# A change to a kernel

A Trainium2 kernel in raw Bass for eight cores. Each change is traced through the code before it is run; then its result is given, and at the end why.

## The inputs

From the reference program:

~~~python
D_MODEL = 1024
BATCH = 1
SEQ = 512
DEPTH = 2
N_MIXERS = 2
HEAD_DIM = 64
N_HEADS = D_MODEL // HEAD_DIM
DILATED_GROUPS = ((128, 1), (512, 4), (2048, 16))
N_GROUPS = len(DILATED_GROUPS)
ROPE_THETA = 500000.0
ROPE_DIM = HEAD_DIM // 4
BLK = 64
CONV_WIDTH = 3
FFN_HIDDEN = -(-8 * D_MODEL // (3 * 256)) * 256
NORM_EPS = 1e-6
NEG_INF = -1e30
kernel_name = "hybrid_dilated_attn_shortconv_adaln_encoder"
_drawn_inputs = setup_inputs
def setup_inputs(seed: int = 0) -> dict:
    key = jax.random.key(seed)
    ks = jax.random.split(key, 16)
    D, F = D_MODEL, FFN_HIDDEN
    n_a = (DEPTH + N_MIXERS - 1) // N_MIXERS
    n_b = DEPTH // N_MIXERS
    nrm = lambda k, shape, fan: jax.random.normal(k, shape, jnp.float32) * (fan ** -0.5)
    return {
        "x": jax.random.normal(ks[0], (BATCH, SEQ, D), jnp.float32),
        "c": jax.random.normal(ks[1], (BATCH, D), jnp.float32),
        "attn_w_qkv": nrm(ks[2], (n_a, D, N_GROUPS * 3 * D), D),
        "attn_w_o": nrm(ks[3], (n_a, D, D), D),
        "conv_w_in": nrm(ks[4], (n_b, D, 3 * D), D),
        "conv_w": nrm(ks[5], (n_b, CONV_WIDTH, D), CONV_WIDTH),
        "conv_w_out": nrm(ks[6], (n_b, D, D), D),
        "ada_w": nrm(ks[7], (DEPTH, D, 6 * D), D),
        "ada_b": 0.02 * jax.random.normal(ks[8], (DEPTH, 6 * D), jnp.float32),
        "norm_mix_g": 1.0 + 0.02 * jax.random.normal(ks[9], (DEPTH, D), jnp.float32),
        "norm_ffn_g": 1.0 + 0.02 * jax.random.normal(ks[10], (DEPTH, D), jnp.float32),
        "ffn_w_in": nrm(ks[11], (DEPTH, D, 2 * F), D),
        "ffn_w_out": nrm(ks[12], (DEPTH, F, D), F),
        "final_g": 1.0 + 0.02 * jax.random.normal(ks[13], (D,), jnp.float32),
    }
def setup_inputs(seed=0):
    import zlib
    import numpy as np
    out = dict(_drawn_inputs(seed))
    spreads = {}
    factors = {'norm_ffn_g': 2.885, 'norm_mix_g': 3.16, 'final_g': 2.779}
    for name, (base, spread) in spreads.items():
        noise = np.random.default_rng([zlib.crc32(name.encode()), seed]).standard_normal(out[name].shape)
        drawn = base * np.exp(spread * noise) if base else spread * noise
        out[name] = __import__('jax').numpy.asarray(drawn.astype(out[name].dtype))
    for name, factor in factors.items():
        out[name] = (out[name] * factor).astype(out[name].dtype)
    return out
~~~

## The kernel

This version passes the check below. Parts that the changes do not touch are left out, as marked.

~~~python
from contextlib import ExitStack
import numpy as np
import concourse.bass as bass
from concourse import mybir
F32 = mybir.dt.float32
F32R = mybir.dt.float32r
ALU = mybir.AluOpType
ACT = mybir.ActivationFunctionType
AXIS = mybir.AxisListType
P = 128
CORES = 8
D = 1024
S = 512
KT = D // P
F = 2816
FT = F // P
DH = 64
HEADS = D // DH
GROUPS = 3
EPS = 1e-6
SCALE = DH ** -0.5
NEG = -1e30
OWN = S // CORES
T = OWN + 2
REACH = 64
W0 = T + 2 * REACH
KEYS = 2 * S + W0
GROUP_ORDER = (1, 2, 0)
KCOL = {1: 0, 2: S, 0: 2 * S}
KLEN = {1: S, 2: S, 0: W0}
VTILE = {1: 0, 2: 4, 0: 8}
VTILES = 10
DILATION = (1, 4, 16)
QUARTERS = 4
QF = D // QUARTERS
SLAB = KT * QF
HALF = D // 2
# ... lines 38 to 49 stand in the diff
KEY_TILES = tuple(("K", g, pair) for g in (1, 0, 2) for pair in (0, 1))
TILES = (("V", 1, (0, 1)), ("V", 1, (2, 3)), ("Q", 1, 0), ("V", 2, (0, 1)), ("V", 2, (2, 3)), ("Q", 2, 0), ("Q", 0, 0),
# ... lines 52 to 56 left out
SLABS_Q = len(SLAB_ORDER)
QKV_SLABS = QUARTERS * SLABS_Q
SLAB_ORDERS = (SLAB_ORDER,) * (QUARTERS - 1) + (SLAB_ORDER_LAST,)
ALL_TILES = TILES * (QUARTERS - 1) + TILES_LAST
QKV_TILES = len(ALL_TILES)
LAST_START = (QUARTERS - 1) * NT
WO = QKV_SLABS
PAIRS = FT // 2
# ... lines 65 to 70 left out
SLABS = FFN_OUT1 + PAIRS
# ... lines 72 to 76 left out
FILL_BANKS = 3
HT_BANK = (3, 6)
DOWN_BANK = 4
NORM_BANK = 6
# ... lines 81 to 112 stand in the diff
    what, g, _ = ALL_TILES[j]
    return quarter(j) * SLABS_Q + SLAB_ORDERS[quarter(j)].index((what[0], g))
# ... lines 115 to 120 left out
def buffers(first, order, more=None):
# ... lines 122 to 124 left out
    slots, before, uses, last, count = [], [], [], {}, {}
# ... lines 126 to 134 left out
        last[slot] = n
        count[slot] = count.get(slot, 0) + 1
# ... lines 137 to 140 left out
HI_SLOT, HI_BEFORE, _ = buffers(HI1, range(HI1 + HI2))
def chunk_buffers():
    slots, before, uses, last, count = [], [], [], {}, {}
    for c in range(JOBS * KT):
        slot = c % (ARING + 2 * len(HEAD_SLOTS)) if c < HEAD_CHUNKS else (c - HEAD_CHUNKS) % ARING
        slots.append(slot)
        before.append(last.get(slot))
        last[slot] = c
        count[slot] = count.get(slot, 0) + 1
# ... lines 150 to 168 stand in the diff
HEAD_AT = ((NT, NT + 2, NT + 3), (NT + 2, NT + 4, NT + 5), (NT + 4, NT + 6, NT + 7), (NT + 6, NT + 8, NT + 9))
HEAD_AT_3RD = ((NT, NT + 2, NT + 3), (NT + 2, NT + 4, NT + 5), (NT + 4, NT + 6, NT + 8), (NT + 6, NT + 8, NT + 9))
HEAD_AT_LAST = ((12, 14, 17), (14, 16, 17), (15, 17, 18), (16, 18, 19))
def head_slots():
    at = {"S": {}, "T": {}, "V": {}}
    for q, heads in enumerate((HEAD_AT,) * (QUARTERS - 2) + (HEAD_AT_3RD, HEAD_AT_LAST)):
        for i in range(4):
            for name, slot in zip("STV", heads[i]):
                at[name].setdefault(q * NT + slot, []).append(4 * q + i)
    return at
AT = head_slots()
# ... lines 180 to 186 stand in the diff
            j = max(j, last_tile(HI_BEFORE[n]))
# ... lines 188 to 204 stand in the diff
            t = nc.alloc_sbuf_tensor_at(name, shape, dt, offset=at[0])
            at[0] += (4 * int(np.prod(shape[1:])) + 63) // 64 * 64
            return t
        def sem(name):
            return ctx.enter_context(nc.semaphore(name))
# ... lines 210 to 218 left out
        v_at = at[0]
        V = sb("values", [P, 2, VTILES, QF])
        prob_at = at[0]
# ... lines 222 to 233 stand in the diff
        cosT = sb("cos", [P, S])
# ... lines 235 to 237 left out
        ropeB = sb("rope_b", [P, S])
# ... lines 239 to 254 stand in the diff
        std = sb("rms", [T, 1])
# ... lines 256 to 260 left out
        rden = sb("denom_inv", [P, 2])
# ... lines 262 to 276 stand in the diff
            wlo2.append(sb(f"w_lo_more{i}", [P, SLAB], F32R))
        at[0] = k_at
        xall = sb("x_all", [P, KT, S])
        at[0] = v_at
        sqall = sb("squares_all", [P, KT, S])
        at[0] = prob_at
        stdall = sb("rms_all", [P, 2, S])
        ones = sb("ones", [P, P])
        assert at[0] <= ada_at
        at[0] = h_at
# ... lines 287 to 291 left out
        at[0] = k_at
# ... lines 293 to 298 left out
        at[0] = v_at + 4 * VTILES * QF
# ... lines 300 to 304 left out
        at[0] = ctok_at = v_at + 4 * (VTILES * QF + SLAB)
# ... lines 306 to 308 left out
        at[0] = ctok_at
        gu_low = sb("gate_up_low", [T, HALF])
        at[0] = prob_at + 4 * SLAB
# ... lines 312 to 316 left out
        at[0] = ada_at
        Sb2 = sb("probs_last", [P, KEYS])
        ps = ctx.enter_context(nc.psum_tensor("ps", [P, 8, 512], F32))
        flat = ps[:, :, :].rearrange("p b n -> p (b n)")
        raw_in = [sem(f"raw_in{i}") for i in range(RING + RING_MORE)]
        ada_in = [sem(f"ada_in{i}") for i in range(ARING + 2 * len(HEAD_SLOTS))]
        x_in = [sem(f"x_in{i}") for i in range(4)]
        xown_in = sem("xown_in")
        small_in = sem("small_in")
        tables_in = sem("tables_in")
# ... lines 327 to 355 stand in the diff
        qk_ready = sem("qk_ready")
# ... lines 357 to 365 left out
        o_ready = sem("o_ready")
# ... lines 367 to 415 left out
        counts = {s_: 0 for s_ in ("x", "hid", "both", "cu", "b")}
        sems = {"x": x_read, "hid": hidtok_ready, "both": both_ready, "cu": cu_ready, "b": b_ready}
        fill_read = []
        for slabs in FILLS:
# ... lines 420 to 431 left out
            fill_read.append((sems[what], counts[what]))
        def hi(n, cols):
            i = HI_SLOT[n]
            return whi1[:, i, cols] if i < HI1 else whi2[:, i - HI1, cols]
        def lo(n, cols):
            i = RAW_SLOT[n]
            return wlo1[:, i, cols] if i < RING else wlo2[i - RING][:, cols]
# ... lines 439 to 453 stand in the diff
            i = ADA_SLOT[c]
            if i < ARING:
                return aring[:, i, :]
            slot, a = divmod(i - ARING, 2)
            return raw1[:, HEAD_SLOTS[slot], a * D:a * D + D]
# ... lines 459 to 464 left out
        def cols_of(i):
            return slice(HALF * i, HALF * i + HALF)
        ALL = slice(0, SLAB)
        WIDE, NARROW = slice(0, T), slice(0, OWN)
        block = ctx.enter_context(nc.Block())
        @block.sync
        def _(sp):
            def load_slab(n):
                slot = RAW_SLOT[n]
# ... lines 474 to 485 stand in the diff
                    sp.wait_ge(pv_done, HEADS)
                elif slot == RING + 4:
                    sp.wait_ge(pv_done, HEADS - 4)
                elif slot == RING + 5:
                    sp.wait_ge(tile_done, last_tile(FFN_IN1 - 1))
# ... lines 491 to 502 stand in the diff
                load_chunk(c)
            load_slab(0)
            load_slab(1)
            for dst, src in ((cosT, rope[0]), (sinT, rope[1]), (mask, masks), (idn, ident), (cw, convw), (edge, edges)):
                sp.dma_start(dst[:, :], src).then_inc(tables_in, 16)
            c = 0
            for n in range(2, SLABS):
# ... lines 510 to 513 left out
                if RAW_BEFORE[n] == QKV_SLABS - 1:
                    sp.dma_start(x[:, :], xown).then_inc(xown_in, 16)
            for i in range(2):
# ... lines 517 to 560 stand in the diff
            def highs(upto):
                for n in range(highs_done[0], min(upto + 1, SLABS)):
                    if HI_BEFORE[n] is not None:
                        act.wait_ge(tile_done, last_tile(HI_BEFORE[n]))
                    elif n >= HI1:
                        act.wait_ge(tile_done, QKV_TILES)
                    act.wait_ge(raw_in[RAW_SLOT[n]], 16 * RAW_USE[n])
                    if n < SLABS - 1:
                        nc.scalar.copy(hi(n, ALL), raw(n, ALL)).then_inc(hi_ready, 1)
                    else:
# ... lines 571 to 577 stand in the diff
                nc.scalar.activation(sqall[:, k, :], xall[:, k, :], ACT.Square).then_inc(sqall_ready, 1)
            act.wait_ge(setup, 1)
            act.wait_ge(ssqall_ready, 1)
            nc.scalar.activation(stdall[:, 0, :], ps[:, NORM_BANK, :], ACT.Sqrt, bias=eps[:, 0:1],
                                 scale=1.0 / D).then_inc(stdall_ready, 1)
            act.wait_ge(gain_ready, 1)
            for k in range(KT):
# ... lines 585 to 592 stand in the diff
            highs(1)
# ... lines 594 to 605 left out
            def take_o(hd):
                act.wait_ge(pv_done, hd + 1)
                pair = hd // 2
                nc.scalar.copy(a_in[:, pair, 0:T], ps[:, OBANK, pair % 2 * T:pair % 2 * T + T]).then_inc(o_hi, 1)
            def take_spread(v, i, bank):
                act.wait_ge(spread_done, 2 * v + i + 1)
                nc.scalar.copy(gate_rows(v, WIDE, cols_of(i)), ps[WIDE, bank, :]).then_inc(gb_ready, 1)
            def high_rotated(j, count):
                what, g, part = ALL_TILES[j]
                act.wait_ge(rotated, count)
                for hd in (0, 1):
                    if what == "QT":
                        src = ropeA[half(hd), 0:2 * GROUPS * T].rearrange("p (a n) -> p a n", a=2 * GROUPS)
                        for i in (hd, 1 - hd):
                            nc.scalar.copy(q_hi[half(i), hd, :, :], src).then_inc(qk_hi, 1)
# ... lines 621 to 633 stand in the diff
                    take_pt(hd)
                for hd in AT["S"].get(j, ()):
                    probs(hd)
                for hd in AT["V"].get(j, ()):
                    if hd % 2:
# ... lines 639 to 649 stand in the diff
                if j >= QKV_TILES:
                    continue
                what, g, part = ALL_TILES[j]
                e = quarter(j) % 2
# ... lines 654 to 662 stand in the diff
                        act.wait_ge(qk_ready, QK_QUARTER * quarter(j))
                    i = GROUP_ORDER.index(g)
                    nc.scalar.copy(qtok[:, i, :], ps[WIDE, j % 2, 0:QF]).then_inc(q_copied, 1)
                if what == "V":
                    act.wait_ge(tile_done, j + 1)
                    n = len(part)
                    src = ps[:, j % 2, 0:n * QF].rearrange("p (a n) -> p a n", a=n)
                    v0 = VTILE[g] + part[0]
                    if g:
                        nc.scalar.copy(V[:, e, v0:v0 + n, :], src).then_inc(v_ready, 1)
                    else:
                        nc.scalar.copy(V[:, e, v0, :], src[:, 0, :]).then_inc(v_ready, 1)
                        nc.scalar.copy(V[0:W0 - P, e, v0 + 1, :], src[0:W0 - P, 1, :]).then_inc(v_ready, 1)
# ... lines 676 to 687 left out
            def norm(i, rows, next_slab, table):
# ... lines 689 to 693 left out
                nc.scalar.activation(std[rows, :], ssq[rows, 2:3], ACT.Sqrt, bias=eps[rows, 0:1],
                                     scale=1.0 / D).then_inc(std_ready, 1)
# ... lines 696 to 744 left out
            def take_cu(i):
# ... lines 746 to 748 left out
                src = ps[:, HT_BANK[i % 2], 0:2 * T].rearrange("p (a n) -> p a n", a=2)
# ... lines 750 to 754 left out
            for i in range(QUARTERS):
# ... lines 756 to 760 left out
                nc.scalar.copy(ctok[:, :], ps[WIDE, FILL_OF[n] % FILL_BANKS, 0:QF]).then_inc(c_ready, 1)
# ... lines 762 to 766 left out
                nc.scalar.copy(btok[NARROW, :], ps[NARROW, FILL_OF[n + 2] % FILL_BANKS, 0:QF]).then_inc(b_ready, 1)
# ... lines 768 to 774 left out
            for i in range(2):
                take_low(6 + i, SLABS - 1, DOWN_BANK + i)
# ... lines 777 to 783 stand in the diff
                dve.wait_ge(link_dve, links[0])
            def lows(upto):
                for n in range(lows_done[0], min(upto + 1, SLABS)):
                    lows_done[0] = n + 1
# ... lines 788 to 852 stand in the diff
                                               in1=hh[:, k, :].bitcast(F32), op0=ALU.add,
                                               op1=ALU.subtract).then_inc(hlo_dve, 1)
# ... lines 855 to 858 left out
            def rotate(j, count):
# ... lines 860 to 862 left out
                src, a, b = ps[:, j % 2, 0:n], ropeA[:, 0:n], ropeB[:, 0:n]
# ... lines 864 to 869 left out
                nc.vector.stream_shuffle(b, src, swap).then_inc(qk_read, 1)
# ... lines 871 to 873 left out
                dve.wait_ge(rotated, count)
            def low_rotated(j, highs):
                what, g, part = ALL_TILES[j]
                for hd in (0, 1):
                    own, other = half(hd), half(1 - hd)
                    if what == "QT":
                        dve.wait_ge(qk_hi, highs + 2 * hd + 2)
                        src = ropeA[own, 0:2 * GROUPS * T].rearrange("p (a n) -> p a n", a=2 * GROUPS)
                        ins = nc.vector.tensor_tensor(q_lo[own, hd, :, :], src, q_hi[own, hd, :, :].bitcast(F32),
                                                      ALU.subtract)
                    else:
                        dve.wait_ge(qk_hi, highs + hd + 1)
                        cols = slice(KCOL[g], KCOL[g] + KLEN[g])
                        ins = nc.vector.tensor_tensor(K[other, part, hd, cols], ropeA[own, 0:KLEN[g]],
                                                      K[own, part, hd, cols].bitcast(F32), ALU.subtract)
                    ins.then_inc(qk_ready, 1)
            def masked(hd):
# ... lines 891 to 898 stand in the diff
                    dve.wait_ge(pt_done, hd)
# ... lines 900 to 903 left out
            def normalise(hd):
# ... lines 905 to 907 left out
                nc.vector.tensor_scalar(probs_at(hd)[WIDE, :], probs_at(hd)[WIDE, :], rden[WIDE, b:b + 1], None,
                                        ALU.mult).then_inc(prob_ready, 1)
            def low_o(hd):
                pair = hd // 2
# ... lines 912 to 923 stand in the diff
                for hd in AT["S"].get(j, ()):
                    masked(hd)
                    for i in chunks[:1]:
                        chunk(HEAD_CHUNKS + i)
                    chunks = chunks[1:]
                    normalise(hd)
# ... lines 930 to 950 stand in the diff
                    if len(halves) == 2 and i == 0:
# ... lines 952 to 955 left out
                    src = ps[rows, banks[i], :]
                    g = gate_rows(v, rows, cols_of(i))
                    if rows is NARROW:
                        dve.wait_ge(low_ready, r + i - 3)
                        nc.vector.tensor_tensor(a, src, low_rows[rows, cols_of(i)], ALU.add).then_inc(x_read, 1)
                        dve.wait_ge(x_read, r + i + 1)
                        link(nc.vector.tensor_tensor(a, a, g, ALU.mult))
                    else:
                        nc.vector.tensor_tensor(a, src, g, ALU.mult).then_inc(x_read, 1)
                        dve.wait_ge(x_read, r + i + 1)
                    xh = x[rows, cols_of(i)]
                    nc.vector.tensor_tensor(xh, xh, a, ALU.add).then_inc(x_upd, 1)
# ... lines 968 to 1063 left out
            for i in range(QUARTERS):
# ... lines 1065 to 1070 left out
                nc.vector.scalar_tensor_tensor(out=cutok[:, :], in0=ctok[:, :], scalar=edge[:, 0:1],
                                               in1=ps[WIDE, FILL_OF[n] % FILL_BANKS, QF:2 * QF],
                                               op0=ALU.mult, op1=ALU.mult).then_inc(cu_ready, 1)
# ... lines 1074 to 1083 left out
            ffn(1, FFN_IN1, FFN_OUT1, NARROW)
            residual(6, SLABS - 1, (DOWN_BANK, DOWN_BANK + 1), NARROW, 3, (0, 1))
# ... lines 1086 to 1120 stand in the diff
                if hd:
                    pe.wait_ge(s_read, hd)
                for i, g in enumerate(GROUP_ORDER):
                    out_ = ps[WIDE, SBANK + i, 0:KLEN[g]]
# ... lines 1125 to 1128 left out
            def transpose(hd):
                pe.wait_ge(prob_ready, hd + 1)
                if hd:
                    pe.wait_ge(pt_ready, hd)
                for i in range(VTILES):
                    n = min(P, KEYS - i * P)
                    a = i % PT_PER_BANK * T
                    last = nc.tensor.transpose(ps[0:n, PTBANK + i // PT_PER_BANK, a:a + T],
                                               probs_at(hd)[WIDE, i * P:i * P + n], idn[WIDE, WIDE])
                last.then_inc(pt_done, 1)
            def values(hd):
# ... lines 1140 to 1146 stand in the diff
                    last = nc.tensor.matmul(ps[half(hd % 2), OBANK, pair % 2 * T:pair % 2 * T + T],
                                            V[0:n, qd % 2, i, col:col + DH], PT[0:n, hd % 2, i, :],
# ... lines 1149 to 1155 left out
            def tile(j):
# ... lines 1157 to 1182 left out
                for a in range(len(part)) if what == "V" else ():
                    t0 = part[a] * P
                    rows = min(P, KLEN[g] - t0)
                    for k in range(KT):
# ... lines 1187 to 1189 left out
                        last = three(ps[0:rows, bank, a * QF:a * QF + QF], hh[:, k, t0:t0 + rows],
                                     hl[:, k, t0:t0 + rows], hi(n, w), lo(n, w), k == 0, k == KT - 1)
                last.then_inc(tile_done, 1)
# ... lines 1193 to 1199 stand in the diff
                    last = nc.tensor.matmul(ps[WIDE, bank, m * P:m * P + P], src[:, k:k + 1].to_broadcast([P, T]),
# ... lines 1201 to 1203 left out
            for k in range(KT):
                pe.wait_ge(sqall_ready, k + 1)
# ... lines 1206 to 1213 stand in the diff
                for hd in AT["T"].get(j, ()):
# ... lines 1215 to 1222 stand in the diff
                    for i in range(2):
                        pe.wait_ge(*tile_read[QKV_TILES - 1 - (QKV_TILES - 1 - i) % 2])
                        spread(0, i, i)
            def product(n, parts, rows, ready=None, per=1, between=None):
# ... lines 1227 to 1232 left out
                for k in range(KT):
# ... lines 1234 to 1238 left out
                    if rows is NARROW:
                        out_ = ps[0:2 * m, f % FILL_BANKS, col:col + QF]
# ... lines 1241 to 1269 left out
            def ffn(layer, n_in, n_out, rows, normed):
# ... lines 1271 to 1277 left out
                for s in range(PAIRS):
                    n = n_out + s
                    weights(n)
# ... lines 1281 to 1288 stand in the diff
                            first, stop = k == 0, k == FT - 1
                            if rows is NARROW:
                                out_ = ps[0:2 * m, DOWN_BANK + hf, :]
# ... lines 1292 to 1343 left out
    qt, masks = tok[:T, None], np.full((T, KEYS), NEG, np.float32)
# ... lines 1345 to 1351 left out
    rope = np.zeros((2, P, S), np.float32)
    rope[0] = 1
# ... lines 1354 to 1357 left out
    edges = np.ones((T, 1), np.float32)
    edges[OWN] = core != 0
# ... lines 1360 to 1364 left out
def weight_stream(qkv, wo, ffn_in, ffn_out, conv_in, conv_out):
    qkv = qkv.reshape(D, GROUPS, 3, D)
    out = []
    for qd in range(QUARTERS):
        cols = slice(qd * QF, qd * QF + QF)
# ... lines 1370 to 1374 left out
        out.append(np.stack([g, u], axis=1).reshape(FT, P, SLAB))
# ... lines 1376 to 1378 left out
    out.append(np.stack([c, u, b], axis=1).reshape(-1, P, SLAB))
# ... lines 1380 to 1384 left out
def feature_major(v):
    return np.ascontiguousarray(v.reshape(-1, P).T)
def kernel(x, c, attn_w_qkv, attn_w_o, conv_w_in, conv_w, conv_w_out, ada_w, ada_b, norm_mix_g, norm_ffn_g,
           ffn_w_in, ffn_w_out, final_g):
    import concourse.bacc as bacc
    from concourse.bass_utils import run_bass_kernel_spmd
# ... lines 1391 to 1405 stand in the diff
    ident = np.eye(P, dtype=np.float32)
    maps = []
    for core in range(CORES):
        masks, rope, edges = core_constants(core)
        x = a["x"][0][core_tokens(core)]
        xT = np.ascontiguousarray(x.T.reshape(KT, P, S).transpose(1, 0, 2))
        maps.append({"xT": xT, "xown": np.ascontiguousarray(x[:T]), **shared, "masks": masks, "rope": rope, "ident": ident, "edges": edges})
    nc = bacc.Bacc("TRN2", target_bir_lowering=False, num_devices=CORES)
    args = [nc.dram_tensor(k, v.shape, mybir.dt.from_np(v.dtype), kind="ExternalInput").ap()
            for k, v in maps[0].items()]
    args.append(nc.dram_tensor("y", (OWN, D), F32, kind="ExternalOutput").ap())
# ... lines 1417 to 1419 left out
~~~

## The check

Each version is built for the chip and then run in the instruction-level simulator with its race detector on. The run must end, and the outputs must be finite and agree with the reference within bounds. A version can fail by a data race, a semaphore race, a deadlock, NaN or inf, wrong values, a read of memory that it has not written, or a refusal by the build. The simulator fills memory that was never written with NaN and refuses most reads of bytes that still belong to an earlier tile.

## Change 1, to the kernel above

~~~diff
--- before.py
+++ after.py
@@ -38,12 +38,10 @@
 RING, RING_MORE = 6, 6
 LATER_ORDER = (10, 0, 1, 2, 3, 4, 6, 5, 8, 7, 9)
 HI1, HI2 = 3, 2
-POOL_LO = 768
-ARING = 3
+ARING = 6
 HEAD_SLOTS = (2, 3, 4, 5)
 JOBS = 12
 FIRST_JOBS = 2
-POOL_JOBS = (3, 6, 8, 11)
 JOB_VEC = (1, 0, 2, 3, 4, 5, 7, 6, 8, 9, 10, 11)
 SLAB_ORDER = (("V", 1), ("Q", 1), ("V", 2), ("Q", 2), ("Q", 0), ("V", 0), ("K", 1), ("K", 0), ("K", 2))
 SLAB_ORDER_LAST = (("V", 1), ("Q", 1), ("Q", 2), ("Q", 0), ("V", 0), ("K", 1), ("K", 2), ("K", 0), ("V", 2))
@@ -81,32 +79,17 @@
 SBANK, PTBANK, OBANK = 2, 5, 7
 SPREADS = ((1, 2), (3, 4))
 SPREAD_BANKS = ((2, 3, 4, 5), (0, 1, 2, 3))
-ADA_COL = 256
-ROWS = D // ADA_COL * KT
 PT_PER_BANK = VTILES // 2
 SH1, SC1, G1, SH2, SC2, G2 = (KT * n for n in range(6))
 L1 = 6 * KT
 GATES = (G1, G2, L1 + G1, L1 + G2, None)
-SLOT_CHUNKS = ((2, 0), (2, 0), (1, 0), (2, 0), (2, 0), (1, 0), (0, 1), (1, 1), (0, 1), (0, 1), (0, 1), (1, 0), (0, 1),
-               (0, 1), (0, 1))
-SLOT_CHUNKS_LAST = ((2, 0), (2, 0), (1, 0), (1, 0), (1, 1), (2, 1), (0, 1), (1, 1), (1, 2), (0, 1), (1, 1), (0, 0),
-                    (0, 0), (0, 0), (0, 0), (0, 0), (0, 0))
-def chunk_order():
-    chunks = [divmod(c, KT) for c in range(FIRST_JOBS * KT)]
-    slots = []
-    left = [iter([(job, k) for job in range(FIRST_JOBS, JOBS) if (job in POOL_JOBS) == by_pool for k in range(KT)])
-            for by_pool in (False, True)]
-    for slot, counts in enumerate(SLOT_CHUNKS * (QUARTERS - 1) + SLOT_CHUNKS_LAST):
-        for queue, n in zip(left, counts):
-            chunks += [next(queue) for _ in range(n)]
-            slots += [slot] * n
-    assert len(chunks) == JOBS * KT
-    return chunks, slots
-CHUNKS, CHUNK_SLOT = chunk_order()
-CHUNK_LAG = 3
+SLOT_CHUNKS = (2, 2, 1, 2, 2, 1, 1, 2, 1, 1, 1, 1, 1, 1, 1)
+SLOT_CHUNKS_LAST = (2, 2, 1, 1, 2, 3, 1, 2, 3, 1, 2, 0, 0, 0, 0, 0, 0)
+CHUNKS = [divmod(c, KT) for c in range(JOBS * KT)]
+CHUNK_SLOT = [slot for slot, n in enumerate(SLOT_CHUNKS * (QUARTERS - 1) + SLOT_CHUNKS_LAST) for _ in range(n)]
+CHUNK_LAG = 5
 HEAD_CHUNKS = FIRST_JOBS * KT
-SCALE_CHUNK = KT + 3
-REDUCE_LAG = 3
+assert len(CHUNK_SLOT) + HEAD_CHUNKS == len(CHUNKS)
 def quarter(j):
     return min(j // NT, QUARTERS - 1)
 def tile_slab(j):
@@ -150,19 +133,6 @@
         uses.append(count[slot])
     return slots, before, uses
 ADA_SLOT, ADA_BEFORE, ADA_USE = chunk_buffers()
-def chunks_by_now(c):
-    by_pool = CHUNKS[c][0] in POOL_JOBS
-    return sum((job in POOL_JOBS) == by_pool for job, _ in CHUNKS[:c + 1])
-def sum_buffers():
-    slots, before, last, n = [], [], {}, 0
-    for job in range(JOBS):
-        slot = 2 if job in POOL_JOBS else n % 2
-        n += job not in POOL_JOBS
-        slots.append(slot)
-        before.append(last.get(slot))
-        last[slot] = job
-    return slots, before
-ACC_SLOT, ACC_BEFORE = sum_buffers()
 def head_chunks(slot):
     own = [ARING + 2 * HEAD_SLOTS.index(slot) + i for i in range(2)]
     return max(c for c in range(HEAD_CHUNKS) if ADA_SLOT[c] in own) + 1
@@ -180,7 +150,7 @@
 SLOTS = max(AT["V"]) + 1
 TAIL = SLOTS - QKV_TILES
 def split_slots():
-    highs, accs, reduced, reduced_at, j = {}, {}, {}, {}, 0
+    highs, j = {}, 0
     for n in range(2, QKV_SLABS + HI1 + HI2):
         j = max(j, first_tile(n - 2) if n - 2 < QKV_SLABS else QKV_TILES)
         if HI_BEFORE[n] is not None:
@@ -188,17 +158,10 @@
         elif n >= HI1:
             j = max(j + 1, QKV_TILES + 1)
         highs.setdefault(j, []).append(n)
-    for job in range(FIRST_JOBS, JOBS):
-        first, done = (CHUNK_SLOT[CHUNKS.index((job, k)) - HEAD_CHUNKS] for k in (0, KT - 1))
-        assert ACC_BEFORE[job] is None or ACC_BEFORE[job] < FIRST_JOBS or first > reduced_at[ACC_BEFORE[job]]
-        acc_at = max(done, reduced_at.get(job - 1, 0)) + 1
-        reduced_at[job] = acc_at + REDUCE_LAG
-        accs.setdefault(acc_at, []).append(job)
-        reduced.setdefault(reduced_at[job], []).append(job)
-    return highs, accs, reduced
-HIGHS_AT, ACC_AT, JOB_SLOT = split_slots()
+    return highs
+HIGHS_AT = split_slots()
 SPREAD_SLOT = QKV_TILES
-def encoder(nc, xT, xown, cT, wstream, adaw, adab, gains, diags, convw, masks, rope, ident, edges, yout):
+def encoder(nc, xT, xown, cb, wstream, adaw, adab, gains, convw, masks, rope, ident, edges, yout):
     with ExitStack() as ctx:
         at = [(nc.sbuf_base + 63) // 64 * 64]
         def sb(name, shape, dt=F32):
@@ -222,12 +185,10 @@
         Sb = sb("probs", [P, KEYS])
         ada_at = at[0]
         aring = sb("ada_ring", [P, ARING, D])
-        acc_at = at[0]
-        acc = sb("ada_acc", [P, 3, D])
         a_at = at[0]
         a_in = sb("act_parts", [P, KT, 2 * T], F32R)
-        acc_hi_at = at[0]
-        acc_hi = sb("ada_acc_hi", [P, D], F32R)
+        cond_at = at[0]
+        cond = sb("cond", [P, D])
         q_hi = sb("queries_hi", [P, 2, 2 * GROUPS, T], F32R)
         q_lo = sb("queries_lo", [P, 2, 2 * GROUPS, T], F32R)
         rope_at = at[0]
@@ -239,16 +200,13 @@
         mask_at = at[0]
         mask = sb("mask", [T, KEYS])
         PT = sb("probs_t", [P, 2, VTILES, T])
-        assert min(rope_at - acc_hi_at, mask_at - rope_at, at[0] - mask_at) >= 4 * SLAB
+        assert min(rope_at - cond_at, mask_at - rope_at, at[0] - mask_at) >= 4 * SLAB
         modv = sb("mod", [P, JOBS * KT])
         bias = sb("ada_bias", [P, JOBS * KT])
-        cond = sb("cond", [P, KT])
         gain = sb("gains", [P, 5 * KT])
         aff = sb("mod_gain", [P, 4 * KT])
         cw = sb("conv_w", [P, 3 * KT])
         edge = sb("edges", [T, 1])
-        ones_r = sb("ones_among_zeros", [P, 2 * P - ROWS], F32R)
-        diag = sb("diag", [P, ROWS])
         idn = sb("ident", [P, P])
         eps = sb("eps", [P, 1])
         ssq = sb("square_sums", [T, 3])
@@ -262,15 +220,11 @@
         assert at[0] <= nc.sbuf_usable_end, (at[0], nc.sbuf_usable_end)
         at[0] = ring_at
         wlo1 = sb("w_lo", [P, RING, SLAB], F32R)
-        at[0] = acc_at
-        acc_lo = sb("ada_acc_lo", [P, 3, D], F32R)
         at[0] = rot_at
         qtok = sb("queries_by_token", [T, GROUPS, QF])
         assert at[0] <= mask_at
-        at[0] = acc_hi_at
-        sums = sb("ada_sums", [P, QF])
         raw2, wlo2 = [], []
-        for i, a in enumerate((rope_at, acc_hi_at, prob_at, mask_at, v_at, v_at + 4 * VTILES * QF)):
+        for i, a in enumerate((rope_at, cond_at, prob_at, mask_at, v_at, v_at + 4 * VTILES * QF)):
             at[0] = a
             raw2.append(sb(f"w_raw_more{i}", [P, SLAB]))
             at[0] = a
@@ -327,29 +281,19 @@
         cond_ready = sem("cond_ready")
         setup = sem("setup")
         zeroed = sem("zeroed")
-        ada_acc = sem("ada_acc")
-        ada_scaled = sem("ada_scaled")
-        ada_acc_half = sem("ada_acc_half")
-        ada_acc_pool = sem("ada_acc_pool")
-        ada_red = sem("ada_red")
-        sums_read = sem("sums_read")
         mod_ready = sem("mod_ready")
         sqall_ready = sem("sqall_ready")
         ssqall_ready = sem("ssqall_ready")
         stdall_ready = sem("stdall_ready")
-        rstdall_ready = sem("rstdall_ready")
         xnall_ready = sem("xnall_ready")
         gain_ready = sem("gain_ready")
         xgall_ready = sem("xgall_ready")
         hhi_ready = sem("hhi_ready")
         hlo_dve = sem("hlo_dve")
-        acc_hi_ready = sem("acc_hi_ready")
-        acc_lo_ready = sem("acc_lo_ready")
         rotated = sem("rotated")
         qk_hi = sem("qk_hi")
         hi_ready = sem("hi_ready")
-        lo_pool = sem("lo_pool")
-        lo_dve = sem("lo_dve")
+        lo_ready = sem("lo_ready")
         tile_done = sem("tile_done")
         q_copied = sem("q_copied")
         qk_read = sem("qk_read")
@@ -439,15 +383,6 @@
         def raw(n, cols):
             i = RAW_SLOT[n]
             return raw1[:, i, cols] if i < RING else raw2[i - RING][:, cols]
-        def summed(c):
-            job, k = CHUNKS[c]
-            if job not in POOL_JOBS:
-                return ada_acc, chunks_by_now(c)
-            if k == 0:
-                return ada_scaled, chunks_by_now(c)
-            return ada_acc_pool, sum(job in POOL_JOBS and k > 0 for job, k in CHUNKS[:c + 1])
-        def vector_summed(job):
-            return summed(CHUNKS.index((job, KT - 1)))
         def out_half(part, hf):
             return part(SLABS - 1, ALL).rearrange("p (a n) -> p a n", a=2)[:, :, cols_of(hf)]
         def ada(c):
@@ -474,12 +409,12 @@
                 if RAW_BEFORE[n] is not None:
                     sp.wait_ge(tile_done, last_tile(RAW_BEFORE[n]))
                 elif slot in HEAD_SLOTS:
-                    sp.wait_ge(ada_acc, head_chunks(slot))
+                    sp.wait_ge(mod_ready, head_chunks(slot))
                 elif slot == RING:
                     sp.wait_ge(qk_ready, QUARTERS * QK_QUARTER)
                 elif slot == RING + 1:
                     sp.wait_ge(s_done, HEADS)
-                    sp.wait_ge(mod_ready, JOBS)
+                    sp.wait_ge(mod_ready, JOBS * KT)
                 elif slot == RING + 2:
                     sp.wait_ge(pt_done, HEADS)
                 elif slot == RING + 3:
@@ -491,12 +426,11 @@
                 sp.dma_start(raw(n, ALL), wstream[n]).then_inc(raw_in[slot], 16)
             def load_chunk(c):
                 if ADA_BEFORE[c] is not None:
-                    sp.wait_ge(*summed(ADA_BEFORE[c]))
+                    sp.wait_ge(mod_ready, ADA_BEFORE[c] + 1)
                 sp.dma_start(ada(c), adaw[CHUNKS[c]]).then_inc(ada_in[ADA_SLOT[c]], 16)
-            sp.dma_start(cond[:, :], cT).then_inc(small_in, 16)
+            sp.dma_start(cond[:, :], cb).then_inc(small_in, 16)
             sp.dma_start(bias[:, :], adab).then_inc(small_in, 16)
             sp.dma_start(gain[:, :], gains).then_inc(small_in, 16)
-            sp.dma_start(diag[:, :], diags).then_inc(small_in, 16)
             for i in range(4):
                 sp.dma_start(xall[:, 2 * i:2 * i + 2, :], xT[:, 2 * i:2 * i + 2, :]).then_inc(x_in[i], 16)
             for c in range(HEAD_CHUNKS):
@@ -517,44 +451,6 @@
                 sp.wait_ge(fin_ready, i + 1)
                 sp.dma_start(yout[:, cols_of(i)], xn[NARROW, cols_of(i)]).then_inc(out_done, 16)
             sp.wait_ge(out_done, 32)
-        @block.gpsimd
-        def _(pool):
-            pool.wait_ge(rstdall_ready, 1)
-            for k in range(KT):
-                nc.gpsimd.tensor_tensor(xall[:, k, :], xall[:, k, :], stdall[:, 1, :], ALU.mult).then_inc(xnall_ready, 1)
-            def low(n):
-                cols = ALL if n < QKV_SLABS else slice(0, POOL_LO)
-                pool.wait_ge(hi_ready, n + 1)
-                nc.gpsimd.tensor_tensor(lo(n, cols), raw(n, cols), hi(n, cols).bitcast(F32),
-                                        ALU.subtract).then_inc(lo_pool, 1)
-            def chunk(c):
-                job, k = CHUNKS[c]
-                if k:
-                    sem_, count = summed(c)
-                    a = acc[:, ACC_SLOT[job], :]
-                    pool.wait_ge(ada_scaled, chunks_by_now(c))
-                    if count > 1:
-                        pool.wait_ge(ada_acc_pool, count - 1)
-                    nc.gpsimd.tensor_tensor(a, a, ada(c), ALU.add).then_inc(ada_acc_pool, 1)
-            low(0)
-            low(1)
-            for j in range(SLOTS):
-                for n in HIGHS_AT.get(j, ()):
-                    low(n)
-                for job in ACC_AT.get(j, ()):
-                    pool.wait_ge(acc_hi_ready, job - FIRST_JOBS + 1)
-                    b = ACC_SLOT[job]
-                    nc.gpsimd.tensor_tensor(acc_lo[:, b, :], acc[:, b, :], acc_hi[:, :].bitcast(F32),
-                                            ALU.subtract).then_inc(acc_lo_ready, 1)
-                for i, slot in enumerate(CHUNK_SLOT):
-                    if slot == j and CHUNKS[HEAD_CHUNKS + i][0] in POOL_JOBS:
-                        chunk(HEAD_CHUNKS + i)
-            for n in range(QKV_SLABS + HI1 + HI2, SLABS - 1):
-                low(n)
-            for hf in range(2):
-                pool.wait_ge(hi_ready, SLABS + hf)
-                nc.gpsimd.tensor_tensor(out_half(lo, hf)[:, 0, :], out_half(raw, hf)[:, 0, :],
-                                        out_half(hi, hf)[:, 0, :].bitcast(F32), ALU.subtract).then_inc(lo_pool, 1)
         @block.scalar
         def _(act):
             highs_done = [0]
@@ -571,7 +467,7 @@
                         for hf in range(2):
                             nc.scalar.copy(out_half(hi, hf), out_half(raw, hf)).then_inc(hi_ready, 1)
                     highs_done[0] = n + 1
-            act.wait_ge(small_in, 64)
+            act.wait_ge(small_in, 48)
             nc.scalar.activation(cond[:, :], cond[:, :], ACT.Silu).then_inc(cond_ready, 1)
             for k in range(KT):
                 act.wait_ge(x_in[k // 2], 16)
@@ -585,8 +481,8 @@
                 act.wait_ge(xnall_ready, k + 1)
                 nc.scalar.activation(xall[:, k, :], xall[:, k, :], ACT.Copy, scale=aff[:, k:k + 1]).then_inc(xgall_ready, 1)
             highs(0)
-            act.wait_ge(mod_ready, FIRST_JOBS)
             for k in range(KT):
+                act.wait_ge(mod_ready, KT + k + 1)
                 act.wait_ge(xgall_ready, k + 1)
                 nc.scalar.activation(hh[:, k, :], xall[:, k, :], ACT.Identity,
                                      bias=modv[:, SH1 + k:SH1 + k + 1]).then_inc(hhi_ready, 1)
@@ -621,13 +517,6 @@
                     else:
                         n = KLEN[g]
                         nc.scalar.copy(K[half(hd), part, hd, KCOL[g]:KCOL[g] + n], ropeA[half(hd), 0:n]).then_inc(qk_hi, 1)
-            def scale_chunk(c):
-                job, k = CHUNKS[c]
-                act.wait_ge(ada_in[ADA_SLOT[c]], 16 * ADA_USE[c])
-                if k == 0 and ACC_BEFORE[job] is not None:
-                    act.wait_ge(ada_red, ACC_BEFORE[job] + 1)
-                dst = ada(c) if k else acc[:, ACC_SLOT[job], :]
-                nc.scalar.activation(dst, ada(c), ACT.Copy, scale=cond[:, k:k + 1]).then_inc(ada_scaled, 1)
             rotations = 0
             for j in range(SLOTS):
                 for hd in AT["T"].get(j, ()):
@@ -639,11 +528,6 @@
                         take_o(hd)
                 for n in HIGHS_AT.get(j, ()):
                     highs(n)
-                for job in ACC_AT.get(j, ()):
-                    act.wait_ge(*vector_summed(job))
-                    if job > FIRST_JOBS:
-                        act.wait_ge(mod_ready, job)
-                    nc.scalar.copy(acc_hi[:, :], acc[:, ACC_SLOT[job], :]).then_inc(acc_hi_ready, 1)
                 if j == SPREAD_SLOT + 1:
                     for i in range(2):
                         take_spread(0, i, i)
@@ -654,9 +538,6 @@
                 if what in ("QT", "K"):
                     rotations += 1
                     high_rotated(j, rotations)
-                for i, slot in enumerate(CHUNK_SLOT):
-                    if slot == j and CHUNKS[HEAD_CHUNKS + i][0] in POOL_JOBS:
-                        scale_chunk(HEAD_CHUNKS + i)
                 if what == "Q":
                     act.wait_ge(tile_done, j + 1)
                     if quarter(j):
@@ -777,7 +658,7 @@
             norm(3, NARROW, None, None)
         @block.vector
         def _(dve):
-            links, lows_done = [0], [QKV_SLABS]
+            links, lows_done = [0], [0]
             def link(ins):
                 links[0] += 1
                 ins.then_inc(link_dve, 1)
@@ -788,65 +669,38 @@
                     if n == SLABS - 1:
                         for hf in range(2):
                             dve.wait_ge(hi_ready, SLABS + hf)
-                            nc.vector.tensor_tensor(out_half(lo, hf)[:, 1, :], out_half(raw, hf)[:, 1, :],
-                                                    out_half(hi, hf)[:, 1, :].bitcast(F32),
-                                                    ALU.subtract).then_inc(lo_dve, 1)
+                            nc.vector.tensor_tensor(out_half(lo, hf), out_half(raw, hf), out_half(hi, hf).bitcast(F32),
+                                                    ALU.subtract).then_inc(lo_ready, 1)
                         continue
-                    cols = slice(POOL_LO, SLAB)
                     dve.wait_ge(hi_ready, n + 1)
-                    nc.vector.tensor_tensor(lo(n, cols), raw(n, cols), hi(n, cols).bitcast(F32),
-                                            ALU.subtract).then_inc(lo_dve, 1)
+                    nc.vector.tensor_tensor(lo(n, ALL), raw(n, ALL), hi(n, ALL).bitcast(F32),
+                                            ALU.subtract).then_inc(lo_ready, 1)
             def chunk(c):
                 job, k = CHUNKS[c]
                 dve.wait_ge(ada_in[ADA_SLOT[c]], 16 * ADA_USE[c])
-                src, a = ada(c), acc[:, ACC_SLOT[job], :]
-                if c < HEAD_CHUNKS:
-                    for half_done, w in ((ada_acc_half, cols_of(0)), (ada_acc, cols_of(1))):
-                        if k == 0:
-                            nc.vector.tensor_scalar(a[:, w], src[:, w], cond[:, 0:1], None, ALU.mult).then_inc(half_done, 1)
-                        else:
-                            dve.wait_ge(half_done, c)
-                            nc.vector.scalar_tensor_tensor(out=a[:, w], in0=src[:, w], scalar=cond[:, k:k + 1],
-                                                           in1=a[:, w], op0=ALU.mult, op1=ALU.add).then_inc(half_done, 1)
-                elif k == 0:
-                    if ACC_BEFORE[job] is not None:
-                        dve.wait_ge(ada_red, ACC_BEFORE[job] + 1)
-                    nc.vector.tensor_scalar(a, src, cond[:, 0:1], None, ALU.mult).then_inc(ada_acc, 1)
-                else:
-                    dve.wait_ge(ada_acc, chunks_by_now(c) - 1)
-                    nc.vector.scalar_tensor_tensor(out=a, in0=src, scalar=cond[:, k:k + 1], in1=a,
-                                                   op0=ALU.mult, op1=ALU.add).then_inc(ada_acc, 1)
-            def mod_add(job):
-                dve.wait_ge(ada_red, job + 1)
-                by_row = sums[:, :].rearrange("p (r m) -> p r m", m=KT)
-                nc.vector.tensor_tensor(by_row, ps[:, OBANK, ADA_COL:].rearrange("p (r m) -> p r m", m=KT),
-                                        diag[:, :].unsqueeze(2).broadcast_to([P, ROWS, KT]),
-                                        ALU.mult).then_inc(sums_read, 1)
-                m = slice(KT * JOB_VEC[job], KT * JOB_VEC[job] + KT)
-                dve.wait_ge(sums_read, job + 1)
-                link(nc.vector.tensor_reduce(modv[:, m], sums[:, :].rearrange("p (r m) -> p m r", m=KT), AXIS.X, ALU.add))
-                nc.vector.tensor_tensor(modv[:, m], modv[:, m], bias[:, m], ALU.add).then_inc(mod_ready, 1)
-                dve.wait_ge(mod_ready, job + 1)
+                m = KT * JOB_VEC[job] + k
+                nc.vector.tensor_tensor_reduce(ada(c), ada(c), cond[:, :], 1.0, bias[:, m:m + 1], ALU.mult, ALU.add,
+                                               modv[:, m:m + 1]).then_inc(mod_ready, 1)
             def mod_gain(i, vec):
                 g = slice(KT * i, KT * i + KT)
+                dve.wait_ge(mod_ready, KT * JOB_VEC.index(vec // KT) + KT)
                 nc.vector.scalar_tensor_tensor(out=aff[:, g], in0=modv[:, vec:vec + KT], scalar=1.0, in1=gain[:, g],
                                                op0=ALU.add, op1=ALU.mult).then_inc(gain_ready, 1)
                 dve.wait_ge(gain_ready, i + 1)
             nc.vector.memset(eps[:, :], EPS)
             link(nc.vector.memset(ones[:, :], 1.0))
-            link(nc.vector.memset(ones_r[:, :].bitcast(F32), 0.0))
-            link(nc.vector.memset(ones_r[:, P - ROWS:P].bitcast(F32), 1.0))
             nc.vector.memset(turn[:, :], 0.0).then_inc(setup, 1)
             dve.wait_ge(cond_ready, 1)
             for c in range(HEAD_CHUNKS):
                 chunk(c)
                 if c == 4:
                     dve.wait_ge(stdall_ready, 1)
-                    nc.vector.reciprocal(stdall[:, 1, :], stdall[:, 0, :]).then_inc(rstdall_ready, 1)
-                if c == SCALE_CHUNK:
-                    mod_add(0)
+                    link(nc.vector.reciprocal(stdall[:, 1, :], stdall[:, 0, :]))
+                if 5 <= c < 5 + KT:
+                    xk = xall[:, c - 5, :]
+                    nc.vector.tensor_tensor(xk, xk, stdall[:, 1, :], ALU.mult).then_inc(xnall_ready, 1)
+                if c == KT:
                     mod_gain(0, SC1)
-            mod_add(1)
             for k in range(KT):
                 dve.wait_ge(hhi_ready, k + 1)
                 nc.vector.scalar_tensor_tensor(out=hl[:, k, :], in0=xall[:, k, :], scalar=modv[:, SH1 + k:SH1 + k + 1],
@@ -891,8 +745,7 @@
                 b = hd % 2
                 dve.wait_ge(s_done, hd + 1)
                 if hd == HEADS - 3:
-                    dve.wait_ge(*vector_summed(JOBS - 1))
-                    dve.wait_ge(*vector_summed(POOL_JOBS[-1]))
+                    dve.wait_ge(mod_ready, JOBS * KT)
                 elif hd > HEADS - 4:
                     dve.wait_ge(pt_done, hd - 1)
                 elif hd >= 1:
@@ -912,12 +765,12 @@
                 dve.wait_ge(o_hi, pair + 1)
                 nc.vector.tensor_tensor(a_in[:, pair, T:2 * T], ps[:, OBANK, pair % 2 * T:pair % 2 * T + T],
                                         a_in[:, pair, 0:T].bitcast(F32), ALU.subtract).then_inc(o_ready, 1)
+            lows(1)
             dve.wait_ge(zeroed, 2)
             dve.wait_ge(tables_in, 6 * 16)
             c, count, highs, made = 0, 0, 0, 0
             for j in range(SLOTS):
-                chunks = [i for i, slot in enumerate(CHUNK_SLOT)
-                          if slot == j and CHUNKS[HEAD_CHUNKS + i][0] not in POOL_JOBS]
+                chunks = [i for i, slot in enumerate(CHUNK_SLOT) if slot == j]
                 for hd in AT["V"].get(j, ()):
                     if hd % 2 and j < QKV_TILES:
                         low_o(hd)
@@ -930,21 +783,21 @@
                 for hd in AT["V"].get(j, ()):
                     if hd % 2 and j >= QKV_TILES:
                         low_o(hd)
-                for job in JOB_SLOT.get(j, ()):
-                    mod_add(job)
+                for n in HIGHS_AT.get(j, ()):
+                    lows(n)
+                for i in chunks[1:]:
+                    chunk(HEAD_CHUNKS + i)
                 if j < QKV_TILES and ALL_TILES[j][0] in ("K", "QT"):
                     count += 1
                     if made:
                         dve.wait_ge(qk_ready, made)
                     rotate(j, count)
-                for i in chunks:
+                for i in chunks[:1]:
                     chunk(HEAD_CHUNKS + i)
                 if j < QKV_TILES and ALL_TILES[j][0] in ("K", "QT"):
                     low_rotated(j, highs)
                     highs += 4 if ALL_TILES[j][0] == "QT" else 2
                     made += 2
-                if j >= QKV_TILES:
-                    lows(WO + j - QKV_TILES)
             def residual(r, n, banks, rows, v, halves):
                 dve.wait_ge(gb_ready, 2 * v + 2)
                 for i in halves:
@@ -1086,35 +939,9 @@
             norm(3, NARROW, None, None)
         @block.tensor
         def _(pe):
-            pairs_done, jobs_done = [0], [0]
-            def o_bank_read(jobs):
-                if jobs:
-                    pe.wait_ge(sums_read, jobs)
-                if pairs_done[0]:
-                    pe.wait_ge(o_ready, pairs_done[0])
-            def reduce_ada(job):
-                pe.wait_ge(*vector_summed(job))
-                o_bank_read(job)
-                if job >= FIRST_JOBS:
-                    pe.wait_ge(acc_lo_ready, job - FIRST_JOBS + 1)
-                out_ = ps[:, OBANK, ADA_COL:]
-                quarters = D // ADA_COL
-                for m in range(quarters):
-                    w = slice(m * ADA_COL, m * ADA_COL + ADA_COL)
-                    a = P - ROWS - m * ROWS
-                    rows = ones_r[:, a:a + P]
-                    first, stop = m == 0, m == quarters - 1
-                    if job < FIRST_JOBS:
-                        last = nc.tensor.matmul(out_, rows.bitcast(F32), acc[:, ACC_SLOT[job], w], start=first, stop=stop)
-                        continue
-                    nc.tensor.matmul(out_, rows, acc_hi[:, w], start=first, stop=False)
-                    last = nc.tensor.matmul(out_, rows, acc_lo[:, ACC_SLOT[job], w], start=False, stop=stop)
-                last.then_inc(ada_red, 1)
-                jobs_done[0] = job + 1
+            pairs_done = [0]
             def weights(n):
-                pe.wait_ge(lo_pool, n + 1)
-                if n >= QKV_SLABS:
-                    pe.wait_ge(lo_dve, n - QKV_SLABS + 1)
+                pe.wait_ge(lo_ready, n + 1)
             def scores(hd):
                 qd, pair, b = hd // 4, hd // 2 % 2, hd % 2
                 pe.wait_ge(qk_ready, keys_ready[2 * qd + pair])
@@ -1140,7 +967,8 @@
                 qd, pair = hd // 4, hd // 2
                 pe.wait_ge(pt_ready, hd + 1)
                 pe.wait_ge(v_ready, values_ready[qd])
-                o_bank_read(jobs_done[0])
+                if pairs_done[0]:
+                    pe.wait_ge(o_ready, pairs_done[0])
                 col = (hd % 4) * DH
                 for i in range(VTILES):
                     n = min(P, KEYS - i * P)
@@ -1193,7 +1021,7 @@
             def spread(v, hf, bank):
                 vec = GATES[v]
                 if vec is not None:
-                    pe.wait_ge(mod_ready, JOB_VEC.index(vec // KT) + 1)
+                    pe.wait_ge(mod_ready, KT * JOB_VEC.index(vec // KT) + KT)
                 src = gain[:, 4 * KT:5 * KT] if vec is None else modv[:, vec:vec + KT]
                 for m in range(4):
                     k = 4 * hf + m
@@ -1206,8 +1034,6 @@
                 last = nc.tensor.matmul(ps[:, NORM_BANK, :], ones[:, :], sqall[:, k, :], start=(k == 0),
                                         stop=(k == KT - 1))
             last.then_inc(ssqall_ready, 1)
-            for job in range(FIRST_JOBS):
-                reduce_ada(job)
             for j in range(SLOTS):
                 for hd in AT["S"].get(j, ()):
                     scores(hd)
@@ -1215,8 +1041,6 @@
                     transpose(hd)
                 for hd in AT["V"].get(j, ()):
                     values(hd)
-                for job in JOB_SLOT.get(j, ()):
-                    reduce_ada(job)
                 if j < QKV_TILES:
                     tile(j)
                 if j == SPREAD_SLOT:
@@ -1281,8 +1105,7 @@
                     pe.wait_ge(hid_lo, layer * PAIRS + s + 1)
                     for hf in range(2):
                         if n == SLABS - 1 and hf:
-                            pe.wait_ge(lo_pool, SLABS + 1)
-                            pe.wait_ge(lo_dve, SLABS + 1 - QKV_SLABS)
+                            pe.wait_ge(lo_ready, SLABS + 1)
                         for a in range(2):
                             k = 2 * s + a
                             w = slice(a * D + hf * HALF, a * D + hf * HALF + HALF)
@@ -1391,15 +1214,14 @@
     a = {k: np.asarray(v) for k, v in locals().items() if k not in ("bacc", "run_bass_kernel_spmd")}
     gains = np.concatenate([feature_major(g) for g in (a["norm_mix_g"][0], a["norm_ffn_g"][0], a["norm_mix_g"][1],
                                                        a["norm_ffn_g"][1], a["final_g"])], axis=1)
-    vecs = a["ada_w"].reshape(2, KT, P, 6, KT, P).transpose(0, 3, 1, 2, 5, 4).reshape(JOBS, KT, P, D)
+    vecs = a["ada_w"].reshape(2, D, 6, KT, P).transpose(0, 2, 3, 4, 1).reshape(JOBS, KT, P, D)
     shared = {
-        "cT": feature_major(a["c"][0]),
+        "cb": np.broadcast_to(a["c"][0], (P, D)),
         "wstream": weight_stream(a["attn_w_qkv"][0], a["attn_w_o"][0], a["ffn_w_in"], a["ffn_w_out"],
                                  a["conv_w_in"][0], a["conv_w_out"][0]),
         "adaw": vecs[list(JOB_VEC)],
         "adab": feature_major(a["ada_b"]),
         "gains": gains,
-        "diags": (np.arange(P)[:, None] % ROWS == np.arange(ROWS)).astype(np.float32),
         "convw": a["conv_w"][0].reshape(3, KT, P).transpose(2, 1, 0).reshape(P, 3 * KT),
     }
     shared = {k: np.ascontiguousarray(v) for k, v in shared.items()}
~~~

### Trace

1. The hunks, in order.
 - Constants: `ARING` 3 to 6; `POOL_LO`, `POOL_JOBS`, `ADA_COL` and `ROWS` go. `SLOT_CHUNKS` becomes plain counts, `CHUNKS` is in natural order and `CHUNK_LAG` is 5.
 - Helpers: `chunks_by_now` and `sum_buffers` go, and `split_slots` returns only `highs`.
 - SBUF: `aring` grows, `acc`, `acc_lo`, `sums`, `ones_r` and `diag` go, and `cond` becomes `[P, D]` in place of `acc_hi`.
 - Semaphores: `ada_acc`, `ada_scaled`, `ada_acc_half`, `ada_acc_pool`, `ada_red`, `lo_pool` and `lo_dve` go; `lo_ready` comes.
 - Sync queue: waits now use `mod_ready` counted per chunk.
 - The gpsimd block is removed.
 - Scalar: `scale_chunk` and the `acc_hi` copy go, and waits are per chunk.
 - Vector: `tensor_tensor_reduce` per chunk, the x normalisation, all lows, and a new order inside a slot.
 - Tensor: `reduce_ada` goes and `weights` waits on one semaphore.
 - Host: `adaw` is transposed and `cb` is broadcast.

2. Chunk counts. `SLOT_CHUNKS` sums to 2+2+1+2+2+1+1+2+1+1+1+1+1+1+1 = 20, three times 60. `SLOT_CHUNKS_LAST` sums to 2+2+1+1+2+3+1+2+3+1+2 = 20. The total is 80, plus 16 head chunks gives 96 = 12·8. The assert holds.

3. Space. `aring` at 6·4096 B replaces ring 3 plus `acc` 3, the same 24 KiB. `cond` at 4096 B replaces `acc_hi` at 4096 B, so the assert on `rope_at - cond_at` keeps its value. Other buffers only shrink. Space closes.

4. Arithmetic. `reshape(2, D, 6, KT, P).transpose(0, 2, 3, 4, 1)` gives layer, vector, output tile, output partition, input. A chunk is `[P outputs, D inputs]`. Multiplying by `cond` (the same row on every partition), summing and starting from `bias[:, m:m + 1]` gives column `m = KT * JOB_VEC[job] + k`. The host reorders by `JOB_VEC`, so chunk and column agree. All operands are fp32 SBUF from partition 0, so no quadrant mismatch arises.

5. Do `cond` and `bias` arrive before use? Three DMAs raise `small_in` to 48, Scalar waits for 48, applies Silu and increments `cond_ready`; Vector waits for it. The later overlay of `cond` by raw slot `RING + 1` waits `mod_ready, JOBS * KT` = 96, met only when every chunk is done. Closed.

6. Head section. At c = 4 the reciprocal goes through `link`, which waits on its own completion, so the multiply at c = 5 reads a finished `stdall[:, 1, :]`. c = 5..12 covers k = 0..7. `stdall_ready` follows all squares through `ssqall_ready`, so the in-place multiply is behind Scalar's reads. `mod_gain(0, SC1)` waits for 8 after chunk 8. SH1 is job 1, and Scalar waits `KT + k + 1` = 9..16, with head chunks issued in ascending order. Correct here.

7. Head ring. There are 6+8 = 14 buffers. Chunks 14 and 15 reuse slots 0 and 1 after `mod_ready` 1 and 2. Raw slots 2..5 wait for 8, 10, 12 and 14, in ascending order. Closed.

8. Lows. `lows(1)` follows Scalar's `highs(0)` and `highs(1)`. `HIGHS_AT` then feeds both queues the same n, and the last slab increments `lo_ready` twice, to `SLABS + 1`, matching the two waits on the tensor queue. `low` and `chunk` on gpsimd have lost all their waiters too. The calls after the attention part are in left-out lines; `lows` is cumulative.

9. Is the issue order of chunks inside a slot still ascending? The loop has `for i in chunks[1:]: chunk(HEAD_CHUNKS + i)` before `rotate`, then `for i in chunks[:1]: chunk(HEAD_CHUNKS + i)`. Slot 0 has no head (the first `AT["S"]` entry is at `NT`) and `chunks = [0, 1]`. Vector therefore issues chunk 17 first and chunk 16 second. Slot 1 issues 19 then 18; slot 2 issues 20; slot 3 issues 22 then 21; slot 4 issues 24 then 23. Where a head is present, the first chunk is taken inside the S loop, so two chunks stay in order. Three chunks [a, b, c] run as a, c, b.

10. What does each reader of the count assume? `load_chunk` waits `sp.wait_ge(mod_ready, ADA_BEFORE[c] + 1)`: it takes the count as "chunks 0..ADA_BEFORE[c] are done". Chunk 22 has ring slot (22-16)%6 = 0 and `ADA_BEFORE` 16, so the wait is for 17. After the head the count is 16, and the seventeenth increment comes from chunk 17. Chunk 16 is still to run, and it reads and also writes `ada(16)` = `aring[:, 0, :]`. The DMA of chunk 22 writes the same bytes.

11. Does another wait on the sync queue cover it? Chunk loads are interleaved with slab loads in left-out lines, so the exact place is not shown. Slab 6 waits for slab 0's last tile, tile 1, which needs only `lo_ready` 1. Slab 7 waits for slab 1's tile, which needs `lo_ready` 2 from `lows(1)` before the slots. Slab 8 waits for slab 2, whose low is in `HIGHS_AT[0]`, issued ahead of both slot-0 chunks. Banks of the early V and Q tiles are freed by Scalar, not Vector. Only slab 9, behind slab 3 whose low is in slot 2, would put chunk 16 behind the sync queue. Chunk 22 is consumed in slot 3, and a lag of 5 points to an earlier load than slab 9, though that stays an inference.

12. The same pattern recurs: load 24 waits for 19, met by chunk 19 while 18 is pending; load 27 waits for 22, met by chunk 22 while 21 is pending; load 29 waits for 24, met by chunk 24 while 23 is pending. Every later two-chunk slot without a head repeats it, but for the last one, whose chunks 94 and 95 no load follows, so a lucky slab wait would have to cover each. The Trainium skill's DMA page gives the completion semaphore as the ordering available to a kernel author. Here the semaphore wait names too low a count for the reordered chunk.

13. Do other counts suffer? `spread(0, ...)` waits 24 for G1, met by chunk 24 before 23, but it runs at `QKV_TILES`, behind weights whose lows follow those chunks. Waits for 96 are exact. Only the ring reuse is exposed. No deadlock follows: a chunk issued early needs only its own DMA, and that load waits on a chunk six earlier, never on its pair partner.

14. Weighing. Layout, counts, space and the head section close. The fault is the swapped order `chunks[1:]` before `chunks[:1]` against `ADA_BEFORE[c] + 1`: the DMA into `aring` and Vector's `tensor_tensor_reduce` on the same slot are left unordered, first at chunk 22 against chunk 16. Increments all come from one in-order queue, so the semaphore itself is not raced; the memory is. The left-out placement of the loads is the only thing that could hide it. The forecast is a data race.

Verdict before the run: it fails with a data race (chance of passing: 21 in 100).

### Result

The version failed with a data race.

~~~text
RaceCondition: Single-core race (core 0)
WRITE(ada_ring_56) without proper synchronization with prior op WRITE(ada_ring_56) which is DVE instruction #61, but this WRITE is only synchronized with DVE instructions through #60. The current op is SDMA packets on HWDGE queue of SP (qSPDynamicHW) engines 0,1,2,3,4,5,6,7,8,9,10,11,12,13,14,15 (#43 on engine 0).
Prior Instruction I-1595 : DVE TENSOR_TENSOR_REDUCE wait:S[ada_in0]>=48 out=[dt.float32@ada_ring_56_set:[[6144, 128], [1, 1024]], dt.float32@mod_67_set+16:[[96, 128], [1, 1]]] in=[dt.float32@ada_ring_56_set:[[6144, 128], [1, 1024]], dt.float32@cond_58_set:[[1024, 128], [1, 1024]], dt.float32@ada_bias_68_set+16:[[96, 128], [1, 1]], 1] isa_opcode=174 verify=True op_name=TENSOR_TENSOR_REDUCE rd1_en=True subdim=0 shape=CustomDveShape.TTSS imm2=0.0 row=1 perf_max=0 stateful=False 
Current Instruction I-182 :  SP DMACopy wait:S[mod_ready]>=17 out=[dt.float32@ada_ring_56_set:[[6144, 128], [1, 1024]]] in=[dt.float32@adaw_set+2883584:[[1024, 128], [1, 1024]]] queue=qSPDynamicHW mode=Copy oob_is_err=True cce_op=AluOpType.bypass single_packet=False ant_dge_precooked=True  update:S[ada_in0]+=16
~~~

## Trying a fix

Steps 9 and 10 found this. `adaw` offset 2883584 is chunk 22; its SP copy waits `mod_ready` 17. The prior DVE instruction #61, with `ada_in0` 48 and `mod` column 16, is chunk 16; the wait reaches only #60, chunk 17. The repair must issue chunks in ascending order in every slot.

~~~diff
--- before.py
+++ after.py
@@ -786,5 +786,5 @@
                 for n in HIGHS_AT.get(j, ()):
                     lows(n)
-                for i in chunks[1:]:
+                for i in chunks[:-1]:
                     chunk(HEAD_CHUNKS + i)
                 if j < QKV_TILES and ALL_TILES[j][0] in ("K", "QT"):
@@ -793,5 +793,5 @@
                         dve.wait_ge(qk_ready, made)
                     rotate(j, count)
-                for i in chunks[:1]:
+                for i in chunks[-1:]:
                     chunk(HEAD_CHUNKS + i)
                 if j < QKV_TILES and ALL_TILES[j][0] in ("K", "QT"):
~~~

Taking `chunks[:-1]` before the rotation and `chunks[-1:]` after it runs each remaining chunk once, in ascending order, and keeps one between `rotate` and `low_rotated`. Then `ADA_BEFORE[c] + 1` names the right increment. No count or space changes, and the wait before the rotation is for an earlier load than before, so no new deadlock is expected. The remaining risk is a second fault that this race hid, likely in the left-out load order or the later `lows` calls. Chance of passing: 82 in 100.

The patched version deadlocked.

~~~text
DeadlockException: Deadlock detected!
simulate(): machine quiescent with 17 timeline(s) still parked — deadlock:
  core 0 I-2181: parked on SemWait { wait: SyncWait { sync_type: semaphore, id: 114, ant_name: Some("ada_in2"), wait_mode: sem_ge_imm, wait_value: Some(208), wait_reg: None }, receive_overhead_ns: 7 }
  core 0 I-2183: parked on DeviceAcquire { device: Engine { engine: DVE, component: WAIT_STAGE }, role: OTHER, parts: DeviceParts { mask: 65535, mode: 0 } }
  core 0 I-2185: parked on DeviceAcquire { device: Engine { engine: DVE, component: WAIT_STAGE }, role: OTHER, parts: DeviceParts { mask: 65535, mode: 0 } }
  core 0 I-2187: parked on DeviceAcquire { device: Engine { engine: DVE, component: WAIT_STAGE }, role: OTHER, parts: DeviceParts { mask: 65535, mode: 0 } }
[cut]
~~~

### A second try, on top of the first

The first fault is gone and another one that it hid now shows. The message, cut after four entries, has DVE at `ada_in2` 208: the thirteenth use of ring slot 2, chunk 84, in slot 50. Its reuse wait, `mod_ready` 79, is met, so SP likely stands earlier, at slab 36. By `LATER_ORDER` that slab likely takes raw slot 10, which waits `pv_done` 12. Head 11's values come at slot 54, after DVE's slot-51 work and, through ACT, `rotate` of slot 52. Chunks up to there must be queued before slab 36. `CHUNK_LAG` 3 to 5 likely moved them behind it; `CHUNK_SLOT` is unchanged in effect. The repair restores that line, as the changed line that sets load placement; `ARING` 6 stays.

~~~diff
--- before.py
+++ after.py
@@ -88,5 +88,5 @@
 CHUNKS = [divmod(c, KT) for c in range(JOBS * KT)]
 CHUNK_SLOT = [slot for slot, n in enumerate(SLOT_CHUNKS * (QUARTERS - 1) + SLOT_CHUNKS_LAST) for _ in range(n)]
-CHUNK_LAG = 5
+CHUNK_LAG = 3
 HEAD_CHUNKS = FIRST_JOBS * KT
 assert len(CHUNK_SLOT) + HEAD_CHUNKS == len(CHUNKS)
~~~

The slot totals equal those of the passing kernel, so a lag of 3 should queue the chunks at its places, ahead of slab 36's wait. Earlier loads could hold SP for ring reuse, but from chunk 22 on each waits only for the chunk six before it, against three before. No space or count changes. The main risk is that the left-out loop uses the lag otherwise; another is the chunk now standing before `rotate`, or a later hidden fault. Chance of passing: 77 in 100.

The patched version passed the check.

The run confirms that ascending chunks and `CHUNK_LAG = 3` pass together; lag 3 was not run without the reordering, and nothing was run on a chip. It does not confirm the slab-36 wait, a guess at left-out lines. The patch cures both faults and gives up the change's lag of 5. "The repair must issue chunks in ascending order" is too strong: reuse waits that name each chunk's true count would also order the copies.

## Why change 1 failed

A count covers a particular item only when that item is among the first that many to finish. `ADA_BEFORE[c] + 1` needs ascending order on Vector. Before the change `for i in chunks:` kept that order and reuse waited on `summed(ADA_BEFORE[c])`.

The second fault follows another rule: a load has to stand in the in-order sync queue ahead of any wait that its own consumer helps to meet. The runs show that the reordering with lag 5 deadlocks and that the same code with lag 3 passes. That the load of chunk 84 stood behind a slab wait is inferred, since the cut message does not show the sync queue, and which slab wait closed the cycle rests on left-out lines. The lag enters neither the reuse count nor Vector's issue order, so lag 3 alone would leave the reuse waits too low. It only moves the loads, and the swapped order was not run with it.

Both rules come from the code's counting and queue order. The Trainium skill's DMA page adds that the semaphore wait is done by the issuing sequencer before dispatch, so nothing holds the raced copy once its sequencer has passed that wait. A chip has the same unordered accesses and can get wrong modulation values; whether it does depends on timing, not run.

The trace in hindsight. Steps 9 and 10 decided the race. The follow-on cases in step 12 recount correctly: the increments after the head come from chunks 17, 16, 19, 18, 20, 22, 21, 24, 23, so the `mod_ready` waits of loads 24, 27 and 29 are too low as well; the patched version has none of these.

One remark in step 9 is false for this code, though the verdict does not rest on it. It says that three chunks [a, b, c] run as a, c, b, which needs a head in the slot. The only three-chunk slots are 5 and 8 of the last quarter, where `AT["S"]` has no head, so they run as b, c, a.

Step 11 rested on left-out lines; the result settles that no earlier slab wait covered chunk 16. Step 13's "No deadlock follows" looked only at the chunk reuse waits. It left out that a load can stand behind a slab wait in the sync queue, and the first patched run deadlocked with Vector waiting for a chunk load. Its remark that only ring reuse is exposed leans on unseen `mod_gain` calls, and no result settles it.

To carry over. When a change reorders work items whose completions share one counting semaphore, write out the issue order and check that each "index + 1" wait still includes the item whose buffer is being reused. When it also moves the loads, check which waits each load stands behind in its queue.
